# A change to a kernel

A Trainium2 kernel in Tile for eight cores. Each change is traced through the code before it is run; then its result is given, and at the end why.

## The inputs

From the reference program:

~~~python
D_MODEL = 1024
BATCH = 1
SEQ = 512
DEPTH = 1
N_Q_HEADS = 8
N_KV_HEADS = 2
HEAD_DIM = 64
ATTN_WIDTH = N_Q_HEADS * HEAD_DIM
WINDOW = 128
BLOCK = 128
CONV_WIDTH = D_MODEL - ATTN_WIDTH
CONV_K = 3
QKV_COLS = (N_Q_HEADS + 2 * N_KV_HEADS) * HEAD_DIM
IN_COLS = QKV_COLS + 3 * CONV_WIDTH
N_EXPERTS = 32
TOP_K = 4
D_FF = D_MODEL
SWIGLU_ALPHA = 1.702
SWIGLU_LIMIT = 7.0
MOE_BLOCK = 128
EPS = 1e-5
kernel_name = "hymba_conv_swa_sink_alibi_moe"
_drawn_inputs = setup_float32
def setup_float32(seed: int = 0) -> dict:
    key = jax.random.key(0)
    ks = jax.random.split(key, 16)
    f32 = jnp.float32
    nrm = lambda k, shape, scale: jax.random.normal(k, shape, f32) * scale
    return {
        'x': nrm(ks[0], (BATCH, SEQ, D_MODEL), 1.0),
        'g_mix': 1.0 + nrm(ks[1], (DEPTH, D_MODEL), 0.02),
        'w_in': nrm(ks[2], (DEPTH, D_MODEL, IN_COLS), D_MODEL ** -0.5),
        'conv_w': nrm(ks[3], (DEPTH, CONV_K, CONV_WIDTH), CONV_K ** -0.5),
        'sinks': nrm(ks[4], (DEPTH, N_Q_HEADS), 0.5),
        'g_attn_out': 1.0 + nrm(ks[5], (DEPTH, ATTN_WIDTH), 0.02),
        'g_conv_out': 1.0 + nrm(ks[6], (DEPTH, CONV_WIDTH), 0.02),
        'w_out': nrm(ks[7], (DEPTH, D_MODEL, D_MODEL), D_MODEL ** -0.5),
        'g_ffn': 1.0 + nrm(ks[8], (DEPTH, D_MODEL), 0.02),
        'w_router': nrm(ks[9], (DEPTH, D_MODEL, N_EXPERTS), D_MODEL ** -0.5),
        'b_router': nrm(ks[10], (DEPTH, N_EXPERTS), 0.01),
        'w1': nrm(ks[11], (DEPTH, N_EXPERTS, D_MODEL, 2 * D_FF), D_MODEL ** -0.5),
        'b1': nrm(ks[12], (DEPTH, N_EXPERTS, 2 * D_FF), 0.02),
        'w2': nrm(ks[13], (DEPTH, N_EXPERTS, D_FF, D_MODEL), D_FF ** -0.5),
        'b2': nrm(ks[14], (DEPTH, N_EXPERTS, D_MODEL), 0.02),
        'g_final': 1.0 + nrm(ks[15], (D_MODEL,), 0.02),
    }
def setup_float32(seed=0):
    import zlib
    import numpy as np
    out = dict(_drawn_inputs(seed))
    spreads = {}
    factors = {'b1': 6.77, 'b2': 7.859, 'g_final': 2.865}
    for name, (base, spread) in spreads.items():
        noise = np.random.default_rng([zlib.crc32(name.encode()), seed]).standard_normal(out[name].shape)
        drawn = base * np.exp(spread * noise) if base else spread * noise
        out[name] = __import__('jax').numpy.asarray(drawn.astype(out[name].dtype))
    for name, factor in factors.items():
        out[name] = (out[name] * factor).astype(out[name].dtype)
    return out
def setup_inputs():
    return {k: jnp.asarray(v).astype(jnp.bfloat16) for k, v in setup_float32(0).items()}
~~~

## The kernel

This version passes the check below.

~~~python
import math
import numpy as np
import ml_dtypes
import concourse.bass as bass
from concourse import mybir
from concourse import libnrt
AF = mybir.ActivationFunctionType
ALU = mybir.AluOpType
BF = mybir.dt.bfloat16
F32 = mybir.dt.float32
F16 = mybir.dt.float16
EPS = 1e-5
C = 96
ALL = [list(range(8))]
def input_shard_spec():
    ax = ("core_a", "core_b", "hbm")
    return {
        "sinks": (None, ax),
        "conv_w": (None, None, ax),
        "g_attn_out": (None, ax),
        "g_conv_out": (None, ax),
        "w1": (None, ax, None, None),
        "b1": (None, ax, None),
        "w2": (None, ax, None, None),
    }
def _slopes():
    t = np.zeros((8, 128), np.float32)
    for h in range(8):
        t[h] = -8.0 * 2.0 ** (-(h + 1.0))
    return t.reshape(1024, 1)
def kernel(tc, ins, outs):
    nc = tc.nc
    x, w_in, w_out = ins["x"], ins["w_in"], ins["w_out"]
    w1, w2 = ins["w1"], ins["w2"]
    stab = nc.inline_tensor(_slopes(), "stab")
    SYNC = mybir.DependencyInfo(mybir.DependencyClass.Sync, mybir.DependencyReason.DATA)
    with (
        tc.sbuf_pool(name="k", bufs=1) as pool,
        tc.sbuf_pool(name="w", bufs=10) as wpool,
        tc.sbuf_pool(name="d", bufs=2) as dp,
        tc.psum_pool(name="ps", bufs=1) as psp,
    ):
        def T(name, shape, dt=BF, p=pool, tag=None):
            return p.tile(list(shape), dt, name=name, tag=tag or name)
        cnt = [0]
        def P(tag, shape, dt=F32):
            cnt[0] += 1
            return psp.tile(list(shape), dt, name=f"p{cnt[0]}", tag=f"b{tag}")
        mix = T("mix", [128, 8, 128])
        mx = T("mx", [128, 8, 128])
        h_own = T("h_own", [128, 512])
        hall = T("hall", [128, 4, 1024])
        M = T("M", [64, 32])
        G = T("G", [64, 32])
        mkp = T("mkp", [128, 7, 4])
        Gm = T("Gm", [128, 4, 4])
        rs = T("rs", [128, 4, 1024])
        fo = T("fo", [128, 512])
        fin = hall[:].rearrange("p a (b f) -> p (a b) f", b=2)
        with tc.collective(
            replica_groups=ALL,
            shared_outs=[mx[:], hall[:], mkp[:], Gm[:], rs[:]],
            sems=10,
        ) as cc, tc.manual_schedule():
            xs = T("xs", [128, 4, 1024], BF, tag="xs")
            vt = T("vt", [32, 128])
            nc.vector.memset(vt[:], 0.0)
            vt2 = T("vt2", [72, 128])
            small = [
                (vt[0:8, :], ins["g_mix"][0].rearrange("(k p) -> k p", p=128)),
                (vt[8:11, 64:128], ins["conv_w"][0]),
                (vt[11:12, 0:64], ins["g_attn_out"][:, :]),
                (vt[11:12, 64:128], ins["g_conv_out"][:, :]),
            ]
            for t in range(4):
                nc.sync.dma_start(out=xs[:, t, :], in_=x[0, t * 128:(t + 1) * 128, :])
                if t == 1:
                    sp = nc.sync.partition_id()
                    q64 = sp * 64
                    kvo = (sp >> 2) * 64
                if t >= 1:
                    nc.sync.dma_start(out=small[t - 1][0], in_=small[t - 1][1])
            nc.sync.dma_start(out=small[3][0], in_=small[3][1])
            wi = T("wi", [128, 3, 8, 128])
            wv = w_in[0].rearrange("(k p) c -> p k c", p=128)
            slope = T("slope", [128, 1], F32)
            snk_b = T("snk_b", [128, 1])
            for g, (o0, o1) in enumerate(((q64, 1280 + q64), (512 + kvo, 1792 + q64), (640 + kvo, 768 + q64))):
                nc.sync.dma_start(out=wi[:, g, :, 0:64], in_=wv[:, :, bass.ds(o0, 64)])
                nc.sync.dma_start(out=wi[:, g, :, 64:128], in_=wv[:, :, bass.ds(o1, 64)])
                if g == 0:
                    nc.sync.dma_start(out=slope[:], in_=stab[bass.ds(sp * 128, 128), :])
                    nc.sync.dma_start(out=snk_b[:], in_=ins["sinks"][0:1, :].to_broadcast([128, 1]))
            nc.sync.dma_start(out=vt2[0:8, :], in_=ins["g_ffn"][0].rearrange("(k p) -> k p", p=128))
            nc.sync.dma_start(out=vt2[8:72, :], in_=ins["b1"][0].rearrange("e (j p) -> (e j) p", p=128))
            wo = T("wo", [128, 8, 1024], BF, tag="big")
            for cc0 in (0, 4):
                for hh in range(2):
                    r0 = hh * 512 + cc0 * 64
                    nc.sync.dma_start(
                        out=wo[hh * 64:hh * 64 + 64, cc0:cc0 + 4],
                        in_=w_out[0, r0:r0 + 256, :].rearrange("(c p) f -> p c f", p=64),
                    )
            xo = T("xo", [128, 512])
            gfb = T("gfb", [128, 512])
            gfin = T("gfin", [128, 512])
            wr = T("wr", [128, 8, 32])
            nc.sync.dma_start(out=wr[:], in_=ins["w_router"][0].rearrange("(k p) e -> p k e", p=128))
            for hh in range(2):
                cs = slice(hh * 512, hh * 512 + 512)
                rsl = slice(hh * 64, hh * 64 + 64)
                nc.sync.dma_start(out=xo[rsl, :], in_=x[0, bass.ds(q64, 64), cs])
                nc.sync.dma_start(out=gfb[rsl, :], in_=ins["g_ffn"][0:1, cs].to_broadcast([64, 512]))
            brb = T("brb", [64, 32])
            nc.sync.dma_start(out=brb[:], in_=ins["b_router"][0:1, :].to_broadcast([64, 32]))
            b2 = T("b2", [32, 1024])
            ahead = [4]
            wdma, todo, W1, W2 = [], [], {}, {}
            def plan():
                for e in range(4):
                    for ci in range(4):
                        W1[e, ci] = w = wpool.tile([128, 8, 2, 256], BF, name=f"w1_{e}_{ci}", tag="w")
                        for g in range(2):
                            c0 = g * 1024 + ci * 256
                            for kh in range(2):
                                yield (w[:, 4 * kh:4 * kh + 4, g, :],
                                       w1[0, e, kh * 512:kh * 512 + 512, c0:c0 + 256].rearrange("(k p) f -> p k f", p=128))
                    for n in range(2):
                        W2[e, n] = w = wpool.tile([128, 8, 512], BF, name=f"w2_{e}_{n}", tag="w")
                        if e == 3 and n == 1:
                            for ch in range(2):
                                for kh in range(2):
                                    c0 = ch * 256
                                    yield (w[:, 4 * kh:4 * kh + 4, c0:c0 + 256],
                                           w2[0, e, kh * 512:kh * 512 + 512, 512 + c0:768 + c0].rearrange("(k p) f -> p k f", p=128))
                        else:
                            for g in range(4):
                                yield (w[:, 2 * g:2 * g + 2, :],
                                       w2[0, e, g * 256:g * 256 + 256, n * 512:n * 512 + 512].rearrange("(k p) f -> p k f", p=128))
            pieces_left = plan()
            def push(n, after=None):
                for _ in range(n):
                    nxt = next(pieces_left, None)
                    if nxt is None:
                        return
                    i = nc.sync.dma_start(out=nxt[0], in_=nxt[1])
                    if len(wdma) >= ahead[0]:
                        tc.add_manual_dep(i.ins, wdma[-ahead[0]].ins.name, SYNC, reason="pace")
                    if after is not None:
                        tc.add_manual_dep(i.ins, after.ins.name, SYNC, reason="turn")
                        after = None
                    wdma.append(i)
            tiny = T("tiny", [128, 1], F32)
            mhalf = T("mhalf", [128, 2], F32)
            nc.gpsimd.memset(mhalf[:], -0.5)
            nc.scalar.activation(tiny[:], mhalf[:, 0:1], AF.Exp)
            warm = T("warm", [128, 512])
            nc.gpsimd.memset(warm[:], 0.0)
            dif = T("dif", [128, 128], F32)
            nc.gpsimd.iota(dif[:], pattern=[[-1, 128]], base=0, channel_multiplier=1, allow_small_or_imprecise_dtypes=True)
            idb = T("ident", [128, 128])
            idf = T("idf", [128, 128], F32)
            idh = T("idh", [128, 128], F16)
            nc.vector.tensor_scalar(out=idh[:], in0=dif[:], scalar1=0.0, scalar2=None, op0=ALU.is_equal)
            nc.vector.tensor_scalar(out=idb[:], in0=dif[:], scalar1=0.0, scalar2=None, op0=ALU.is_equal)
            ident = idb
            idb = idb[:]
            nc.vector.tensor_scalar(out=idf[:], in0=dif[:], scalar1=0.0, scalar2=None, op0=ALU.is_equal)
            upp_t = T("upp", [128, 128])
            nc.vector.tensor_scalar(out=upp_t[:], in0=dif[:], scalar1=0.0, scalar2=None, op0=ALU.is_le)
            upp = upp_t[:]
            pairf = T("pairf", [128, 128], F32)
            for o in (0, 64):
                nc.vector.tensor_tensor(out=pairf[:, o:o + 64], in0=idf[:, 0:64], in1=idf[:, 64:128], op=ALU.add)
            s16 = T("s16", [128, 16], F32)
            nc.vector.tensor_reduce(out=s16[:], in_=idf[:].rearrange("p (r q) -> p q r", q=16), axis=mybir.AxisListType.X, op=ALU.add)
            dist = T("dist", [128, 256], F32)
            nc.gpsimd.iota(dist[:], pattern=[[-1, 256]], base=128, channel_multiplier=1, allow_small_or_imprecise_dtypes=True)
            bia = T("bia", [128, 256], F32)
            pen = T("pen", [128, 256], F32)
            nc.vector.tensor_scalar(out=pen[:], in0=dist[:], scalar1=0.0, scalar2=-1e30, op0=ALU.is_lt, op1=ALU.mult)
            nc.vector.tensor_scalar(out=bia[:], in0=dist[:], scalar1=128.0, scalar2=-1e30, op0=ALU.is_ge, op1=ALU.mult)
            nc.vector.tensor_tensor(out=pen[:], in0=pen[:], in1=bia[:], op=ALU.add)
            iot = T("iot", [128, C])
            nc.gpsimd.iota(iot[:], pattern=[[1, C]], base=1, channel_multiplier=0, allow_small_or_imprecise_dtypes=True)
            iota = iot[:]
            upad = T("upad", [128, 514])
            nc.gpsimd.memset(upad[64:128, 0:2], 0.0)
            def late_consts():
                nc.gpsimd.memset(ones[:], 1.0)
                nc.gpsimd.memset(mkp[:, 0:3, :], 0.0)
                nc.gpsimd.memset(msk2[:], 0.0)
                nc.gpsimd.memset(msk2[0:64, 0:1], 1.0)
                nc.gpsimd.memset(msk2[64:128, 1:2], 1.0)
                nc.gpsimd.memset(selt[:], 0.0)
                nc.gpsimd.memset(s3[:], 0.0)
                for a in range(4):
                    nc.gpsimd.tensor_copy(out=selt[:, a, 16 * a:16 * a + 16], in_=s16[:])
            ones = T("ones", [128, 128])
            msk2 = T("msk2", [128, 2])
            mask2 = msk2[:]
            selt = T("selt", [128, 4, 64])
            sel = selt[:]
            s3 = T("s3", [128, 2], F32)
            def heat(n, bank=7):
                pw = P(bank, [128, 512])
                for _ in range(n):
                    nc.tensor.matmul(pw[:], lhsT=warm[:, 0:128], rhs=warm[:], start=True, stop=True)
            heat(6)
            vec1 = T("vec1", [128, 32], F32)
            vec = T("vec", [128, 72], F32)
            vecb = T("vecb", [128, 8])
            b1p = T("b1p", [128, 64], F32)
            snk = T("snk", [128, 1], F32)
            dg = T("dg", [128, 3, 64])
            def pow_half(name, m, n, width=1):
                r = T(name + "r", [n, width], F32)
                nc.gpsimd.tensor_tensor(out=r[:], in0=m, in1=mhalf[0:n, 0:width], op=ALU.pow)
                return r
            qkv = T("qkv", [128, 3, 512], F16)
            vn = T("vn", [128, 4, 64], F16)
            sb = T("sb", [128, 4, 257], F32)
            ssq = T("ssq", [128, 4], F32)
            junk = T("junk", [128, 1024])
            xT = T("xT", [128, 8, 512], F16, tag="xT")
            xn, rx = {}, {}
            junkv = T("junkv", [128, 1024])
            def norm_sq(t):
                if t == 1:
                    nc.vector.tensor_tensor_reduce(
                        out=junkv[:], in0=xs[:, t, :], in1=xs[:, t, :], scale=1.0, scalar=0.0,
                        op0=ALU.mult, op1=ALU.add, accum_out=ssq[:, t:t + 1])
                else:
                    nc.scalar.activation(junk[:], xs[:, t, :], AF.Square, accum_out=ssq[:, t:t + 1])
                m = T(f"m{t}", [128, 1], F32)
                nc.gpsimd.tensor_scalar(out=m[:], in0=ssq[:, t:t + 1], scalar1=1.0 / 1024, scalar2=EPS, op0=ALU.mult, op1=ALU.add)
                rx[t] = pow_half(f"r{t}", m[:], 128)
            def norm_x(t):
                xn[t] = T("xn", [128, 1024], F16, dp)
                nc.vector.tensor_scalar(out=xn[t][:], in0=xs[:, t, :], scalar1=rx[t][:, 0:1], scalar2=None, op0=ALU.mult)
            def norm_b(t):
                for half in range(2):
                    pt = P((2 * t + half) % 4, [128, 4, 128], F16)
                    for k in range(4):
                        kk = half * 4 + k
                        nc.tensor.transpose(pt[:, k, :], xn[t][:, kk * 128:(kk + 1) * 128], idh[:])
                    dst = xT[:, half * 4:half * 4 + 4, t * 128:(t + 1) * 128]
                    if half == 0:
                        nc.scalar.activation(dst, pt[:], AF.Copy)
                    else:
                        nc.vector.tensor_copy(out=dst, in_=pt[:])
            def fold(g, eng):
                eng.tensor_tensor(out=wi[:, g].bitcast(F16), in0=wi[:, g], in1=vecb[:].unsqueeze(2).to_broadcast([128, 8, 128]), op=ALU.mult)
            def gemm(g, th):
                for k in range(8):
                    nc.tensor.matmul(pg3[g][:, th * 256:th * 256 + 256], lhsT=wi[:, g, k, :].bitcast(F16), rhs=xT[:, k, th * 256:th * 256 + 256], start=(k == 0), stop=(k == 7))
            norm_sq(0)
            norm_sq(1)
            norm_sq(2)
            pv = P(6, [128, 32], BF)
            nc.tensor.transpose(pv[:], vt[:], idb[0:32, 0:32])
            nc.vector.tensor_copy(out=vec1[:], in_=pv[:])
            nc.vector.tensor_copy(out=vecb[:], in_=vec1[:, 0:8])
            heat(2)
            norm_x(0)
            norm_x(1)
            norm_b(0)
            heat(1)
            norm_sq(3)
            norm_x(2)
            norm_b(1)
            heat(1)
            fold(0, nc.vector)
            norm_x(3)
            norm_b(2)
            norm_b(3)
            fold(1, nc.gpsimd)
            fold(2, nc.vector)
            nc.vector.tensor_copy(out=snk[:], in_=snk_b[:])
            nc.vector.scalar_tensor_tensor(out=bia[:], in0=dist[:], scalar=slope[:, 0:1], in1=pen[:], op0=ALU.mult, op1=ALU.add)
            for k in range(3):
                nc.gpsimd.tensor_scalar(out=dg[64:128, k, :], in0=ident[64:128, 64:128], scalar1=vec1[64:128, 8 + k:9 + k], scalar2=None, op0=ALU.mult)
            nc.gpsimd.tensor_copy(out=sb[:, :, 256:257], in_=snk[:].unsqueeze(1).to_broadcast([128, 4, 1]))
            pg3 = [P(4 + g, [128, 512]) for g in range(3)]
            gemm(0, 0)
            gemm(0, 1)
            nc.scalar.activation(qkv[:, 0, :], pg3[0][:], AF.Copy)
            gemm(1, 0)
            gemm(1, 1)
            nc.vector.tensor_copy(out=qkv[:, 1, :], in_=pg3[1][:])
            gemm(2, 0)
            hi = slice(64, 128)
            pss = [P(0, [128, 2, 256]), P(1, [128, 2, 256])]
            for n in range(4):
                s0, s1 = n * 128, n * 128 + 128
                j0 = 128 if n == 0 else 0
                k0 = s0 if n == 0 else s0 - 128
                nc.tensor.matmul(pss[n // 2][:, n % 2, j0:256], lhsT=qkv[0:64, 0, s0:s1], rhs=qkv[0:64, 1, k0:s1], start=True, stop=True)
            gemm(2, 1)
            nc.gpsimd.tensor_tensor(out=upad[hi, 2:514], in0=qkv[hi, 0, :], in1=qkv[hi, 1, :], op=ALU.mult)
            pes, dens, pTs, pns = {}, {}, {}, {}
            def soft_a(n):
                j0 = 128 if n == 0 else 0
                ps = pss[n // 2][:, n % 2]
                mm = T(f"mm{n}", [128, 1], F32)
                nc.vector.tensor_tensor_reduce(
                    out=sb[:, n, j0:256], in0=ps[:, j0:256], in1=bia[:, j0:256], scale=0.125, scalar=snk[:, 0:1],
                    op0=ALU.add, op1=ALU.max, accum_out=mm[:])
                nm = T(f"nm{n}", [128, 1], F32)
                nc.vector.tensor_scalar(out=nm[:], in0=mm[:], scalar1=-1.0, scalar2=None, op0=ALU.mult)
                pes[n] = T(f"pe{n}", [128, 257], F16)
                dens[n] = T(f"den{n}", [128, 1], F32)
                nc.scalar.activation(pes[n][:, j0:257], sb[:, n, j0:257], AF.Exp, bias=nm[:, 0:1], accum_out=dens[n][:])
            def soft_b(n):
                j0 = 128 if n == 0 else 0
                rden = T(f"rden{n}", [128, 1], F32)
                nc.vector.reciprocal(out=rden[:], in_=dens[n][:])
                pns[n] = T("pn", [128, 256], F16, dp)
                nc.vector.tensor_scalar(out=pns[n][:, j0:256], in0=pes[n][:, j0:256], scalar1=rden[:, 0:1], scalar2=None, op0=ALU.mult)
            def soft_c(n):
                j0 = 128 if n == 0 else 0
                pp = P((3, 7, 5, 0)[n], [128, 256], F16)
                for j in ([1] if n == 0 else [0, 1]):
                    nc.tensor.transpose(pp[:, j * 128:j * 128 + 128], pns[n][:, j * 128:j * 128 + 128], idh[:])
                pTs[n] = T(f"pT{n}", [128, 256], F16)
                if n == 3:
                    nc.vector.tensor_copy(out=pTs[n][:, j0:256], in_=pp[:, j0:256])
                else:
                    nc.scalar.activation(pTs[n][:, j0:256], pp[:, j0:256], AF.Copy)
            soft_a(0)
            soft_a(1)
            nc.scalar.activation(qkv[:, 2, :], pg3[2][:], AF.Copy)
            soft_b(0)
            soft_a(2)
            po = P(2, [128, 4, 64], F16)
            for n in range(4):
                nc.tensor.transpose(po[:, n, :], qkv[0:64, 2, n * 128:n * 128 + 128], idh[0:64, 0:64])
            nc.scalar.activation(vn[:], po[:], AF.Copy)
            py = P(4, [128, 512])
            for k in range(3):
                nc.tensor.matmul(py[hi, :], lhsT=dg[hi, k, :], rhs=upad[hi, k:k + 512], start=(k == 0), stop=(k == 2))
            soft_b(1)
            soft_a(3)
            soft_c(0)
            soft_c(1)
            soft_b(2)
            cm = T("cm", [128, 512], F32)
            cmv = cm[hi, :].rearrange("p (s t) -> p s t", s=8)
            nc.vector.tensor_tensor(out=cm[hi, :], in0=py[hi, :], in1=qkv[hi, 2, :], op=ALU.mult)
            nc.gpsimd.tensor_scalar(out=mix[hi, :, 0:64], in0=cmv, scalar1=vec1[hi, 11:12], scalar2=None, op0=ALU.mult)
            soft_b(3)
            soft_c(2)
            soft_c(3)
            pq = P(1, [64, 512])
            for n in range(4):
                js = [1] if n == 0 else [0, 1]
                for j in js:
                    nc.tensor.matmul(pq[:, n * 128:n * 128 + 128], lhsT=vn[:, n - 1 + j, :], rhs=pTs[n][:, j * 128:j * 128 + 128], start=(j == js[0]), stop=(j == 1))
            pqv = pq[:].rearrange("p (s t) -> p s t", s=8)
            nc.scalar.activation(mix[hi, :, 64:128], cmv, AF.Square)
            nc.scalar.activation(mix[0:64, :, 64:128], pqv, AF.Square)
            nc.vector.tensor_scalar(out=mix[0:64, :, 0:64].bitcast(F16), in0=pqv, scalar1=vec1[0:64, 11:12], scalar2=None, op0=ALU.mult)
            push(14)
            i = cc.remote_dma_broadcast_einops(mx[:], mix[:], remote_sem=cc.sems[0], rearrange="R p S t -> S p R t")
            push(14)
            cc.wait_inc(cc.sems[0], i, acquire=[mx[:]])
            pv2 = P(6, [128, 72], BF)
            nc.tensor.transpose(pv2[:], vt2[:], idb[0:72, 0:72])
            nc.vector.tensor_copy(out=vec[:], in_=pv2[:])
            heat(10)
            late_consts()
            nc.gpsimd.tensor_scalar(out=b1p[:], in0=vec[:, 8:72], scalar1=1.0, scalar2=None, op0=ALU.add)
            pA = P(2, [128, 512])
            pC = P(3, [128, 512])
            psq = P(4, [128, 2])
            for hh in range(2):
                for c_ in range(8):
                    nc.tensor.matmul(psq[64 * hh:64 * hh + 64, :], lhsT=mx[:, c_, 64:128], rhs=mask2, start=(c_ == 0), stop=(c_ == 7))
            for c in range(8):
                for rr, pp in ((0, pA), (1, pC)):
                    for hh in range(2):
                        lh = mx[64 * rr:64 * rr + 64, c, 0:64]
                        nc.tensor.matmul(
                            pp[64 * hh:64 * hh + 64, :], lhsT=lh if rr else lh.bitcast(F16),
                            rhs=wo[64 * rr:64 * rr + 64, c, 512 * hh:512 * hh + 512], start=(c == 0), stop=(c == 7))
            sq2 = T("sq2", [128, 2], F32)
            nc.vector.tensor_scalar(out=sq2[:], in0=psq[:], scalar1=1.0 / 512, scalar2=EPS, op0=ALU.mult, op1=ALU.add)
            wrf = T("wrf", [128, 8, 32], F32)
            nc.vector.tensor_tensor(
                out=wrf[:], in0=wr[:], in1=vec[:, 0:8].unsqueeze(2).to_broadcast([128, 8, 32]), op=ALU.mult)
            rac = pow_half("rac", sq2[:], 128, 2)
            x1 = T("x1", [128, 512], F32)
            xc = T("xc", [128, 512], F32)
            nc.scalar.activation(xc[:], pC[:], AF.Copy, scale=rac[:, 1:2])
            nc.vector.scalar_tensor_tensor(out=x1[:], in0=pA[:], scalar=rac[:, 0:1], in1=xo[:], op0=ALU.mult, op1=ALU.add)
            nc.vector.tensor_tensor(out=x1[:], in0=x1[:], in1=xc[:], op=ALU.add)
            s2 = T("s2", [128, 1], F32)
            nc.scalar.activation(junk[:, 0:512], x1[:], AF.Square, accum_out=s2[:])
            px = P(5, [128, 4, 128])
            for j in range(4):
                nc.tensor.transpose(px[:, j, :], x1[:, j * 128:j * 128 + 128], idf[:])
            pz = P(6, [128, 1])
            nc.tensor.matmul(pz[:], lhsT=pairf[:], rhs=s2[:], start=True, stop=True)
            m2 = T("m2", [128, 1], F32)
            nc.vector.tensor_scalar(out=m2[:], in0=pz[:], scalar1=1.0 / 1024, scalar2=EPS, op0=ALU.mult, op1=ALU.add)
            r2 = pow_half("r2_", m2[:], 128)
            x1T = T("x1T", [128, 4, 128], F32)
            nc.scalar.activation(x1T[:], px[:], AF.Copy)
            nc.vector.scalar_tensor_tensor(out=h_own[:], in0=x1[:], scalar=r2[:, 0:1], in1=gfb[:], op0=ALU.mult, op1=ALU.mult)
            def send_h(hh):
                i = cc.remote_dma_broadcast_einops(
                    hall[:, :, 512 * hh:512 * hh + 512], h_own[64 * hh:64 * hh + 64, :], remote_sem=cc.sems[1 + hh],
                    repeat="R (a q) f -> S (R q) a f", sizes={"a": 4, "q": 16})
                cc.wait_inc(cc.sems[1 + hh], i, acquire=[hall[:, :, 512 * hh:512 * hh + 512]])
            send_h(0)
            pl = P(6, [64, 32])
            for j in range(8):
                hh, jj = divmod(j, 4)
                nc.tensor.matmul(pl[:], lhsT=x1T[:, jj, 64 * hh:64 * hh + 64], rhs=wrf[:, j, :], start=(j == 0), stop=(j == 7))
            lg = T("lg", [64, 32], F32)
            nc.vector.scalar_tensor_tensor(out=lg[:], in0=pl[:], scalar=r2[0:64, 0:1], in1=brb[:], op0=ALU.mult, op1=ALU.add)
            m8 = T("m8", [64, 8], F32)
            nc.vector.max(out=m8[:], in_=lg[:])
            nc.vector.tensor_scalar(out=M[:], in0=lg[:], scalar1=m8[:, 3:4], scalar2=None, op0=ALU.is_ge)
            i = cc.remote_dma_broadcast_einops(
                mkp[:, 3:7, :], M[:], remote_sem=cc.sems[3], rearrange="R (a q) (S e) -> S (R q) a e", sizes={"a": 4, "q": 16})
            cc.wait_inc(cc.sems[3], i, acquire=[mkp[:, 3:7, :]])
            send_h(1)
            push(12)
            for hh in range(2):
                cs = slice(hh * 512, hh * 512 + 512)
                nc.sync.dma_start(out=gfin[hh * 64:hh * 64 + 64, :], in_=ins["g_final"][cs].unsqueeze(0).to_broadcast([64, 512]))
            nc.sync.dma_start(out=b2[:], in_=ins["b2"][0])
            nm0 = T("nm0", [64, 1], F32)
            nc.vector.tensor_scalar(out=nm0[:], in0=m8[:, 0:1], scalar1=-1.0, scalar2=None, op0=ALU.mult)
            eg = T("eg", [64, 32], F32)
            nc.scalar.activation(eg[:], lg[:], AF.Exp, bias=nm0[:, 0:1])
            tiny2 = T("tiny2", [64, 1], F32)
            nc.scalar.activation(tiny2[:], eg[:, 0:1], AF.Sigmoid)
            em = T("em", [64, 32], F32)
            sg_ = T("sg_", [64, 1], F32)
            nc.vector.scalar_tensor_tensor(
                out=em[:], in0=lg[:], scalar=m8[:, 3:4], in1=eg[:], op0=ALU.is_ge, op1=ALU.mult, accum_out=sg_[:])
            rg = T("rg", [64, 1], F32)
            nc.vector.reciprocal(out=rg[:], in_=sg_[:])
            nc.vector.tensor_scalar(out=G[:], in0=em[:], scalar1=rg[:, 0:1], scalar2=None, op0=ALU.mult)
            i = cc.remote_dma_broadcast_einops(
                Gm[:], G[:], remote_sem=cc.sems[4], rearrange="R (a q) (S e) -> S (R q) a e", sizes={"a": 4, "q": 16})
            cc.wait_inc(cc.sems[4], i, acquire=[Gm[:]])
            mk = mkp[:, 3:7, :]
            pc = P(7, [128, 4, 4])
            nc.tensor.matmul(pc[:], lhsT=upp, rhs=mk, start=True, stop=False)
            for a in range(1, 4):
                nc.tensor.matmul(pc[:], lhsT=ones[:], rhs=mkp[:, 3 - a:7 - a, :], start=False, stop=(a == 3))
            pos = T("pos", [128, 4, 4], F32)
            nc.vector.tensor_tensor(out=pos[:], in0=pc[:], in1=mk, op=ALU.mult)
            Pe, PGT = {}, {}
            pgt_all = T("pgt_all", [C, 4, 4, 128], BF, tag="sb")
            Gf = T("Gf", [128, 4, 4], F32)
            GT = T("GT", [32, 64])
            def build_p(e):
                p_ = T("Pe", [128, 4, C], BF, dp)
                for a in range(4):
                    nc.vector.tensor_scalar(out=p_[:, a, :], in0=iota, scalar1=pos[:, a, e:e + 1], scalar2=None, op0=ALU.is_equal)
                Pe[e] = p_
            pgs = {}
            def build_g(e):
                pgs[e] = pg = T("pg", [128, 4, C], BF, dp)
                for a in range(4):
                    nc.vector.tensor_scalar(out=pg[:, a, :], in0=iota, scalar1=pos[:, a, e:e + 1], scalar2=Gf[:, a, e:e + 1], op0=ALU.is_equal, op1=ALU.mult)
            def turn_g(e):
                pg = pgs[e]
                pt = P(6, [C, 4, 128], BF)
                for a in range(4):
                    nc.tensor.transpose(pt[:, a, :], pg[:, a, :], idb)
                g_ = pgt_all[:, e]
                nc.scalar.activation(g_, pt[:], AF.Copy)
                PGT[e] = g_
            def gather(e):
                xg = T("xg", [128, 8, C], BF, dp)
                for half in range(2):
                    pg = P((0, 7)[half], [128, 4, C])
                    for kk in range(4):
                        k = half * 4 + kk
                        for a in range(4):
                            nc.tensor.matmul(pg[:, kk, :], lhsT=hall[:, a, k * 128:k * 128 + 128], rhs=Pe[e][:, a, :], start=(a == 0), stop=(a == 3))
                    if half:
                        nc.scalar.activation(xg[:, 4:8], pg[:], AF.Copy)
                    else:
                        nc.vector.tensor_copy(out=xg[:, 0:4], in_=pg[:])
                return xg
            hb = [0]
            def ffn1(e, xg, extra=()):
                aT = T("aT", [128, 8, C], BF, dp)
                for ci in range(4):
                    if e == 3:
                        comb(ci)
                    hb[0] += 1
                    ph = P(1 + hb[0] % 3, [128, 4, C])
                    for q in range(4):
                        g, jj = divmod(q, 2)
                        for k in range(8):
                            nc.tensor.matmul(ph[:, q, :], lhsT=W1[e, ci][:, k, g, jj * 128:jj * 128 + 128], rhs=xg[:, k, :], start=(k == 0), stop=(k == 7))
                    push(4)
                    gl = T("gl", [128, 2, C], F32, dp)
                    ln = T("ln", [128, 2, C], F32, dp)
                    for jj in range(2):
                        b = e * 16 + 2 * ci + jj
                        nc.vector.tensor_scalar(out=gl[:, jj], in0=ph[:, jj], scalar1=vec[:, 8 + b:9 + b], scalar2=7.0, op0=ALU.add, op1=ALU.min)
                    sg = T("sg", [128, 2, C], F32, dp)
                    nc.scalar.activation(sg[:], gl[:], AF.Sigmoid, scale=1.702)
                    for jj in range(2):
                        b = e * 16 + 2 * ci + jj
                        nc.vector.tensor_scalar(out=ln[:, jj], in0=ph[:, 2 + jj], scalar1=b1p[:, b + 8:b + 9], scalar2=8.0, op0=ALU.add, op1=ALU.min)
                    nc.vector.scalar_tensor_tensor(out=ln[:], in0=ln[:], scalar=-6.0, in1=gl[:], op0=ALU.max, op1=ALU.mult)
                    nc.gpsimd.tensor_tensor(out=aT[:, 2 * ci:2 * ci + 2, :], in0=ln[:], in1=sg[:], op=ALU.mult)
                    for f in extra[ci:ci + 1]:
                        f()
                return aT
            def comb(a):
                for n in range(2):
                    pk = P(6 + n, [128, 512])
                    for f in range(3):
                        nc.tensor.matmul(pk[:], lhsT=PGT[f][:, a, :], rhs=ysb[0:C, f, n * 512:n * 512 + 512], start=(f == 0), stop=(f == 2))
                    dst = accp[:, a, n * 512:n * 512 + 512]
                    if n:
                        nc.scalar.activation(dst, pk[:], AF.Copy)
                    else:
                        nc.vector.tensor_copy(out=dst, in_=pk[:])
            def gates():
                nc.vector.tensor_copy(out=Gf[:], in_=Gm[:])
                pgt = P(6, [32, 64], BF)
                nc.tensor.transpose(pgt[:], G[:], idb[0:64, 0:64])
                nc.vector.tensor_copy(out=GT[:], in_=pgt[:])
            accp = T("accp", [128, 4, 1024], BF, tag="xT")
            part = T("part", [128, 4, 1024], BF, tag="big")
            ysb = T("ysb", [128, 4, 1024], BF, tag="xs")
            def ffn2(e, aT, c0, w, bank, split=False):
                py = P(bank, [C, w])
                n, o = divmod(c0, 512)
                for f in range(8):
                    nc.tensor.matmul(py[:], lhsT=aT[:, f, :], rhs=W2[e, n][:, f, o:o + w], start=(f == 0), stop=(f == 7))
                if n:
                    nc.vector.tensor_copy(out=ysb[0:C, e, c0:c0 + w], in_=py[:])
                else:
                    nc.scalar.activation(ysb[0:C, e, c0:c0 + w], py[:], AF.Copy)
            build_p(0)
            xg = gather(0)
            for e in range(4):
                ex = [lambda e=e: build_p(e + 1) if e < 3 else None,
                      lambda e=e: gates() if e == 0 else build_g(e) if e < 3 else None,
                      lambda e=e: build_g(0) if e == 0 else build_g(3) if e == 2 else None]
                aT = ffn1(e, xg, ex)
                if e < 3:
                    xg = gather(e + 1)
                    turn_g(e)
                    if e == 2:
                        turn_g(3)
                    for n in range(2):
                        ffn2(e, aT, n * 512, 512, 4 + n)
                        push(4)
            x2 = T("x2", [128, 512], F32, tag="cm")
            xg2 = T("xg2", [128, 512], F32, tag="xc")
            pieces = [(0, 512), (512, 256), (768, 256)]
            def evac(k, dst, src):
                if k % 2:
                    nc.scalar.activation(dst, src, AF.Copy)
                else:
                    nc.vector.tensor_copy(out=dst, in_=src)
            late, banks = {}, {}
            def inject(pi):
                c0, w = pieces[pi]
                per = 512 // w
                banks[pi] = []
                for a in range(4):
                    if a % per == 0:
                        banks[pi].append(P(((4, 5, 6, 7), (2, 3), (4, 5))[pi][a // per], [128, per, w]))
                    late[pi, a] = banks[pi][-1][:, a % per]
                    nc.tensor.matmul(late[pi, a], lhsT=idb, rhs=accp[:, a, c0:c0 + w], start=(a % per == 0), stop=False, skip_group_check=True)
            def last(ks, fs):
                for pi in ks:
                    c0, w = pieces[pi]
                    n, o = divmod(c0, 512)
                    for f in fs:
                        nc.tensor.matmul(pys[pi], lhsT=aT[:, f, :], rhs=W2[3, n][:, f, o:o + w], start=(f == 0), stop=(f == 7), skip_group_check=True)
            def keep(pi):
                c0, w = pieces[pi]
                evac(0 if pi else 1, ysb[0:C, 3, c0:c0 + w], pys[pi])
            def finish(pi):
                c0, w = pieces[pi]
                for a in range(4):
                    nc.tensor.matmul(late[pi, a], lhsT=PGT[3][:, a, :], rhs=ysb[0:C, 3, c0:c0 + w], start=False, stop=True, skip_group_check=True)
                    per = 512 // w
                    if a % per == per - 1:
                        b = a // per
                        evac(b, part[:, b * per:b * per + per, c0:c0 + w], banks[pi][b][:])
                i = cc.remote_dma_broadcast_einops(
                    rs[:, :, c0:c0 + w], part[:, :, c0:c0 + w], remote_sem=cc.sems[5 + pi], rearrange="R (S q) a f -> S (R q) a f")
                cc.wait_inc(cc.sems[5 + pi], i, acquire=[rs[:, :, c0:c0 + w]])
            def reduce(pi):
                c0, w = pieces[pi]
                hh, o = divmod(c0, 512)
                rr = slice(64 * hh, 64 * hh + 64)
                z = P((6, 7, 0)[pi], [128, 512])
                zs = z[rr, o:o + w]
                nc.tensor.matmul(zs, lhsT=GT[:], rhs=b2[:, c0:c0 + w], start=True, stop=False)
                for a in range(4):
                    nc.tensor.matmul(zs, lhsT=sel[:, a, :], rhs=rs[:, a, c0:c0 + w], start=False, stop=(a == 3))
                xx = x2[rr, o:o + w]
                nc.vector.tensor_tensor(out=xx, in0=zs, in1=x1[rr, o:o + w], op=ALU.add)
                nc.scalar.activation(junk[rr, o:o + w], xx, AF.Square, accum_out=s3[rr, (1 if pi == 2 else 0):(2 if pi == 2 else 1)])
                nc.gpsimd.tensor_tensor(out=xg2[rr, o:o + w], in0=xx, in1=gfin[rr, o:o + w], op=ALU.mult)
            y0, y1 = P(0, [C, 512]), P(1, [C, 2, 256])
            pys = [y0[:], y1[:, 0], y1[:, 1]]
            inject(0)
            last((0,), range(6))
            inject(1)
            last((0,), (6, 7))
            keep(0)
            last((1,), range(8))
            keep(1)
            finish(0)
            last((2,), range(8))
            keep(2)
            finish(1)
            inject(2)
            finish(2)
            reduce(0)
            reduce(1)
            pzs = P(1, [128, 1])
            nc.tensor.matmul(pzs[:], lhsT=pairf[:], rhs=s3[:, 0:1], start=True, stop=False)
            reduce(2)
            nc.tensor.matmul(pzs[:], lhsT=pairf[:], rhs=s3[:, 1:2], start=False, stop=True)
            m3 = T("m3_", [128, 1], F32)
            nc.vector.tensor_scalar(out=m3[:], in0=pzs[:], scalar1=1.0 / 1024, scalar2=EPS, op0=ALU.mult, op1=ALU.add)
            r3 = pow_half("r3_", m3[:], 128)
            nc.scalar.activation(fo[:, 0:192], xg2[:, 0:192], AF.Copy, scale=r3[:, 0:1])
            nc.vector.tensor_scalar(out=fo[:, 192:512], in0=xg2[:, 192:512], scalar1=r3[:, 0:1], scalar2=None, op0=ALU.mult)
            for arm in tc.SwitchCoreId([mybir.EngineType.Pool], n=128):
                r = arm.logical % 8
                base = arm.logical - r
                tgt = libnrt.CoreAddress.from_physical(libnrt.logical_to_physical_core_id(base, arm.node_id_4))
                cc.remote_dma(
                    fin[:, r, :], fo[:], remote_sem=cc.sems[8 + r // 4], pid=tgt.pnc, routing_id=arm.pa.rid,
                    dma_engine_mask=libnrt.get_dma_mask_from_physical(
                        int(arm) % 128, libnrt.logical_to_physical_core_id(base, arm.node_id_4)))
                if r == 0:
                    for die in range(2):
                        total = sum(
                            libnrt.get_dma_mask_from_physical(
                                libnrt.logical_to_physical_core_id(base + v, arm.node_id_4), int(arm) % 128).bit_count()
                            for v in range(4 * die, 4 * die + 4))
                        cc.wait_inc(cc.sems[8 + die], total, acquire=[fin[:, 4 * die:4 * die + 4]])
        for die in range(2):
            for hh in range(2):
                nc.sync.dma_start(
                    out=outs[0][0, 256 * die:256 * die + 256, hh * 512:hh * 512 + 512].rearrange("(r t) f -> t r f", t=64),
                    in_=fin[64 * hh:64 * hh + 64, 4 * die:4 * die + 4])
~~~

## The check

Each version is built for the chip and then run in the instruction-level simulator with its race detector on. The run must end, and the outputs must be finite and agree with the reference within bounds. A version can fail by a data race, a semaphore race, a deadlock, NaN or inf, wrong values, a read of memory that it has not written, or a refusal by the build. The simulator fills memory that was never written with NaN and refuses most reads of bytes that still belong to an earlier tile. Tile gives a tile its slot at its first write; tiles of one tag take their slots in the order in which the code first writes them, while other ready work may be reordered; a deadlock over slots is found when the kernel is built.

## Change 1, to the kernel above

~~~diff
--- before.py
+++ after.py
@@ -104,13 +104,12 @@
             xo = T("xo", [128, 512])
             gfb = T("gfb", [128, 512])
             gfin = T("gfin", [128, 512])
+            row1 = T("row1", [1, 1024], BF, tag="junkv")
+            nc.sync.dma_start(out=row1[:], in_=ins["g_ffn"][:, :])
             wr = T("wr", [128, 8, 32])
             nc.sync.dma_start(out=wr[:], in_=ins["w_router"][0].rearrange("(k p) e -> p k e", p=128))
             for hh in range(2):
-                cs = slice(hh * 512, hh * 512 + 512)
-                rsl = slice(hh * 64, hh * 64 + 64)
-                nc.sync.dma_start(out=xo[rsl, :], in_=x[0, bass.ds(q64, 64), cs])
-                nc.sync.dma_start(out=gfb[rsl, :], in_=ins["g_ffn"][0:1, cs].to_broadcast([64, 512]))
+                nc.sync.dma_start(out=xo[hh * 64:hh * 64 + 64, :], in_=x[0, bass.ds(q64, 64), hh * 512:hh * 512 + 512])
             brb = T("brb", [64, 32])
             nc.sync.dma_start(out=brb[:], in_=ins["b_router"][0:1, :].to_broadcast([64, 32]))
             b2 = T("b2", [32, 1024])
@@ -187,7 +186,6 @@
             upad = T("upad", [128, 514])
             nc.gpsimd.memset(upad[64:128, 0:2], 0.0)
             def late_consts():
-                nc.gpsimd.memset(ones[:], 1.0)
                 nc.gpsimd.memset(mkp[:, 0:3, :], 0.0)
                 nc.gpsimd.memset(msk2[:], 0.0)
                 nc.gpsimd.memset(msk2[0:64, 0:1], 1.0)
@@ -197,6 +195,12 @@
                 for a in range(4):
                     nc.gpsimd.tensor_copy(out=selt[:, a, 16 * a:16 * a + 16], in_=s16[:])
             ones = T("ones", [128, 128])
+            nc.gpsimd.memset(ones[:], 1.0)
+            def spread(row, dst, bank):
+                pb = P(bank, [128, 512])
+                for hh in range(2):
+                    nc.tensor.matmul(pb[64 * hh:64 * hh + 64, :], lhsT=ones[0:1, 0:64], rhs=row[0:1, 512 * hh:512 * hh + 512], start=True, stop=True)
+                nc.scalar.activation(dst[:], pb[:], AF.Copy)
             msk2 = T("msk2", [128, 2])
             mask2 = msk2[:]
             selt = T("selt", [128, 4, 64])
@@ -367,7 +371,8 @@
             pv2 = P(6, [128, 72], BF)
             nc.tensor.transpose(pv2[:], vt2[:], idb[0:72, 0:72])
             nc.vector.tensor_copy(out=vec[:], in_=pv2[:])
-            heat(10)
+            spread(row1, gfb, 5)
+            heat(9)
             late_consts()
             nc.gpsimd.tensor_scalar(out=b1p[:], in0=vec[:, 8:72], scalar1=1.0, scalar2=None, op0=ALU.add)
             pA = P(2, [128, 512])
@@ -427,9 +432,8 @@
             cc.wait_inc(cc.sems[3], i, acquire=[mkp[:, 3:7, :]])
             send_h(1)
             push(12)
-            for hh in range(2):
-                cs = slice(hh * 512, hh * 512 + 512)
-                nc.sync.dma_start(out=gfin[hh * 64:hh * 64 + 64, :], in_=ins["g_final"][cs].unsqueeze(0).to_broadcast([64, 512]))
+            row2 = T("row2", [1, 1024], BF, tag="cm")
+            nc.sync.dma_start(out=row2[:], in_=ins["g_final"][:].unsqueeze(0))
             nc.sync.dma_start(out=b2[:], in_=ins["b2"][0])
             nm0 = T("nm0", [64, 1], F32)
             nc.vector.tensor_scalar(out=nm0[:], in0=m8[:, 0:1], scalar1=-1.0, scalar2=None, op0=ALU.mult)
@@ -454,8 +458,9 @@
                 nc.tensor.matmul(pc[:], lhsT=ones[:], rhs=mkp[:, 3 - a:7 - a, :], start=False, stop=(a == 3))
             pos = T("pos", [128, 4, 4], F32)
             nc.vector.tensor_tensor(out=pos[:], in0=pc[:], in1=mk, op=ALU.mult)
-            Pe, PGT = {}, {}
-            pgt_all = T("pgt_all", [C, 4, 4, 128], BF, tag="sb")
+            Pe = {}
+            pgt = T("pgt", [128, 3, 4, 128], BF, tag="sb")
+            pgall = T("pgall", [128, 4, 384])
             Gf = T("Gf", [128, 4, 4], F32)
             GT = T("GT", [32, 64])
             def build_p(e):
@@ -463,19 +468,32 @@
                 for a in range(4):
                     nc.vector.tensor_scalar(out=p_[:, a, :], in0=iota, scalar1=pos[:, a, e:e + 1], scalar2=None, op0=ALU.is_equal)
                 Pe[e] = p_
-            pgs = {}
+            spots = {
+                0: [(0, 96, 0)],
+                1: [(64, 32, 96), (0, 64, 128)],
+                2: [(0, 64, 192), (64, 32, 352)],
+                3: [(0, 96, 256)],
+            }
             def build_g(e):
-                pgs[e] = pg = T("pg", [128, 4, C], BF, dp)
+                for s0, w, c0 in spots[e]:
+                    for a in range(4):
+                        nc.vector.tensor_scalar(
+                            out=pgall[:, a, c0:c0 + w], in0=iota[:, s0:s0 + w], scalar1=pos[:, a, e:e + 1], scalar2=Gf[:, a, e:e + 1],
+                            op0=ALU.is_equal, op1=ALU.mult)
+            def turn_g(b):
+                pt = P(6, [128, 4, 128], BF)
                 for a in range(4):
-                    nc.vector.tensor_scalar(out=pg[:, a, :], in0=iota, scalar1=pos[:, a, e:e + 1], scalar2=Gf[:, a, e:e + 1], op0=ALU.is_equal, op1=ALU.mult)
-            def turn_g(e):
-                pg = pgs[e]
-                pt = P(6, [C, 4, 128], BF)
-                for a in range(4):
-                    nc.tensor.transpose(pt[:, a, :], pg[:, a, :], idb)
-                g_ = pgt_all[:, e]
-                nc.scalar.activation(g_, pt[:], AF.Copy)
-                PGT[e] = g_
+                    nc.tensor.transpose(pt[:, a, :], pgall[:, a, 128 * b:128 * b + 128], idb)
+                nc.scalar.activation(pgt[:, b], pt[:], AF.Copy)
+            def evac(k, dst, src):
+                if k % 2:
+                    nc.scalar.activation(dst, src, AF.Copy)
+                else:
+                    nc.vector.tensor_copy(out=dst, in_=src)
+            def keep_y(e, src, c0, w, k):
+                for s0, n_, r0 in spots[e]:
+                    b, o = divmod(r0, 128)
+                    evac(k, ysb[o:o + n_, b, c0:c0 + w], src[s0:s0 + n_])
             def gather(e):
                 xg = T("xg", [128, 8, C], BF, dp)
                 for half in range(2):
@@ -517,33 +535,31 @@
                     for f in extra[ci:ci + 1]:
                         f()
                 return aT
+            late, banks = {}, {0: []}
             def comb(a):
-                for n in range(2):
-                    pk = P(6 + n, [128, 512])
-                    for f in range(3):
-                        nc.tensor.matmul(pk[:], lhsT=PGT[f][:, a, :], rhs=ysb[0:C, f, n * 512:n * 512 + 512], start=(f == 0), stop=(f == 2))
-                    dst = accp[:, a, n * 512:n * 512 + 512]
-                    if n:
-                        nc.scalar.activation(dst, pk[:], AF.Copy)
-                    else:
-                        nc.vector.tensor_copy(out=dst, in_=pk[:])
+                pk = P(4 + a, [128, 1, 512])
+                banks[0].append(pk)
+                late[0, a] = pk[:, 0]
+                for b in range(2):
+                    nc.tensor.matmul(pk[:, 0], lhsT=pgt[:, b, a, :], rhs=ysb[:, b, 0:512], start=(b == 0), stop=False, skip_group_check=True)
+                pk = P(0, [128, 512])
+                for b in range(2):
+                    nc.tensor.matmul(pk[:], lhsT=pgt[:, b, a, :], rhs=ysb[:, b, 512:1024], start=(b == 0), stop=(b == 1))
+                evac(a, accp[:, a, :], pk[:])
             def gates():
                 nc.vector.tensor_copy(out=Gf[:], in_=Gm[:])
                 pgt = P(6, [32, 64], BF)
                 nc.tensor.transpose(pgt[:], G[:], idb[0:64, 0:64])
                 nc.vector.tensor_copy(out=GT[:], in_=pgt[:])
-            accp = T("accp", [128, 4, 1024], BF, tag="xT")
+            accp = T("accp", [128, 4, 512], BF, tag="xT")
             part = T("part", [128, 4, 1024], BF, tag="big")
-            ysb = T("ysb", [128, 4, 1024], BF, tag="xs")
+            ysb = T("ysb", [128, 3, 1024], BF, tag="xs")
             def ffn2(e, aT, c0, w, bank, split=False):
                 py = P(bank, [C, w])
                 n, o = divmod(c0, 512)
                 for f in range(8):
                     nc.tensor.matmul(py[:], lhsT=aT[:, f, :], rhs=W2[e, n][:, f, o:o + w], start=(f == 0), stop=(f == 7))
-                if n:
-                    nc.vector.tensor_copy(out=ysb[0:C, e, c0:c0 + w], in_=py[:])
-                else:
-                    nc.scalar.activation(ysb[0:C, e, c0:c0 + w], py[:], AF.Copy)
+                keep_y(e, py, c0, w, n)
             build_p(0)
             xg = gather(0)
             for e in range(4):
@@ -553,30 +569,23 @@
                 aT = ffn1(e, xg, ex)
                 if e < 3:
                     xg = gather(e + 1)
-                    turn_g(e)
-                    if e == 2:
-                        turn_g(3)
+                    for b in ((), (0,), (1, 2))[e]:
+                        turn_g(b)
                     for n in range(2):
                         ffn2(e, aT, n * 512, 512, 4 + n)
                         push(4)
             x2 = T("x2", [128, 512], F32, tag="cm")
             xg2 = T("xg2", [128, 512], F32, tag="xc")
             pieces = [(0, 512), (512, 256), (768, 256)]
-            def evac(k, dst, src):
-                if k % 2:
-                    nc.scalar.activation(dst, src, AF.Copy)
-                else:
-                    nc.vector.tensor_copy(out=dst, in_=src)
-            late, banks = {}, {}
             def inject(pi):
                 c0, w = pieces[pi]
                 per = 512 // w
                 banks[pi] = []
                 for a in range(4):
                     if a % per == 0:
-                        banks[pi].append(P(((4, 5, 6, 7), (2, 3), (4, 5))[pi][a // per], [128, per, w]))
+                        banks[pi].append(P((None, (2, 3), (4, 5))[pi][a // per], [128, per, w]))
                     late[pi, a] = banks[pi][-1][:, a % per]
-                    nc.tensor.matmul(late[pi, a], lhsT=idb, rhs=accp[:, a, c0:c0 + w], start=(a % per == 0), stop=False, skip_group_check=True)
+                    nc.tensor.matmul(late[pi, a], lhsT=idb, rhs=accp[:, a, c0 - 512:c0 - 512 + w], start=(a % per == 0), stop=False, skip_group_check=True)
             def last(ks, fs):
                 for pi in ks:
                     c0, w = pieces[pi]
@@ -585,11 +594,11 @@
                         nc.tensor.matmul(pys[pi], lhsT=aT[:, f, :], rhs=W2[3, n][:, f, o:o + w], start=(f == 0), stop=(f == 7), skip_group_check=True)
             def keep(pi):
                 c0, w = pieces[pi]
-                evac(0 if pi else 1, ysb[0:C, 3, c0:c0 + w], pys[pi])
+                keep_y(3, pys[pi], c0, w, 0 if pi else 1)
             def finish(pi):
                 c0, w = pieces[pi]
                 for a in range(4):
-                    nc.tensor.matmul(late[pi, a], lhsT=PGT[3][:, a, :], rhs=ysb[0:C, 3, c0:c0 + w], start=False, stop=True, skip_group_check=True)
+                    nc.tensor.matmul(late[pi, a], lhsT=pgt[:, 2, a, :], rhs=ysb[:, 2, c0:c0 + w], start=False, stop=True, skip_group_check=True)
                     per = 512 // w
                     if a % per == per - 1:
                         b = a // per
@@ -612,9 +621,8 @@
                 nc.gpsimd.tensor_tensor(out=xg2[rr, o:o + w], in0=xx, in1=gfin[rr, o:o + w], op=ALU.mult)
             y0, y1 = P(0, [C, 512]), P(1, [C, 2, 256])
             pys = [y0[:], y1[:, 0], y1[:, 1]]
-            inject(0)
+            inject(1)
             last((0,), range(6))
-            inject(1)
             last((0,), (6, 7))
             keep(0)
             last((1,), range(8))
@@ -651,8 +659,9 @@
                                 libnrt.logical_to_physical_core_id(base + v, arm.node_id_4), int(arm) % 128).bit_count()
                             for v in range(4 * die, 4 * die + 4))
                         cc.wait_inc(cc.sems[8 + die], total, acquire=[fin[:, 4 * die:4 * die + 4]])
-        for die in range(2):
+        for r0, r1 in ((0, 1), (1, 4), (4, 8)):
             for hh in range(2):
+                hs = slice(64 * hh, 64 * hh + 64)
                 nc.sync.dma_start(
-                    out=outs[0][0, 256 * die:256 * die + 256, hh * 512:hh * 512 + 512].rearrange("(r t) f -> t r f", t=64),
-                    in_=fin[64 * hh:64 * hh + 64, 4 * die:4 * die + 4])
+                    out=outs[0][0, 64 * r0:64 * r1, hh * 512:hh * 512 + 512].rearrange("(r t) f -> t r f", t=64),
+                    in_=fin[hs, r0:r1] if r0 else fo[hs].unsqueeze(1))
~~~

### Trace

1. The diff, hunk by hunk.
 - `row1` [1,1024] BF, tag "junkv", is loaded on the SP queue. The two `gfb` broadcast loads go; the `xo` loads stay.
 - The memset of `ones` moves out of `late_consts`. `spread` is defined: two matmuls into a PSUM bank and an ACT copy.
 - `spread(row1, gfb, 5)` is added after the wait on `sems[0]`; `heat(10)` becomes `heat(9)`.
 - The two `gfin` loads go; `row2` [1,1024], tag "cm", is loaded.
 - Per-expert `PGT` becomes three packed blocks `pgt` (tag "sb") and `pgall`, placed by `spots`. `evac` and `keep_y` are defined here.
 - `comb` leaves columns 0:512 open in banks 4 to 7 and evacuates columns 512:1024 through bank 0. `accp` and `ysb` shrink.
 - `turn_g` is called per block, `inject(0)` goes and `inject(1)` comes earlier. `finish` uses block 2.
 - The output is stored in three pieces, the first from `fo`.

2. `row1`: who shares tag "junkv"? The pool is `tc.sbuf_pool(name="k", bufs=1)`, and `T` uses `tag or name`. `junkv = T("junkv", [128, 1024])` gives no tag, so its tag is also "junkv". There are two tiles and one slot. The first write of `row1` is `nc.sync.dma_start(out=row1[:], ...)` among the input loads. The first write of `junkv` is in `norm_sq(1)`: `tensor_tensor_reduce(out=junkv[:], ..., accum_out=ssq[:, t:t + 1])`. In code order the load of `row1` comes first, so `row1` takes the slot and `junkv` must wait for its release.

3. When is `row1` released? After its last reader, the matmuls in `spread(row1, gfb, 5)`: `rhs=row[0:1, 512 * hh:512 * hh + 512]`. That call is written after `cc.wait_inc(cc.sems[0], ...)`, far below `norm_sq(1)`. Can those matmuls run while the DVE is held at `norm_sq(1)`? Under `tc.manual_schedule()` the TensorE work above them includes `norm_b(1)`, which transposes `xn[1]`. `xn[1]` comes from `norm_x(1)` with `rx[1]`, which needs `m1`, which needs `ssq[:, 1:2]`, which only the held `tensor_tensor_reduce` writes. Under this manual schedule TensorE issues its instructions in the order in which the kernel wrote them, so the matmuls of `spread` stay behind those of `norm_b(1)`.

4. Does some line break this ring? `ones` is now set early on Pool, so that operand does not matter. Moving `spread` ahead would need reordering of PE, but even its bank needs care: bank 5 holds `pg3[1]`, whose tile is written by `gemm(1, 0)` and read into `qkv`, then `pp` of `soft_c(2)`, before the bank 5 tile of `spread`. By the tag order on "b5", the tile of `spread` is the later one, and `gemm(1, 0)` reads `xT`, which needs all four `norm_b`. So the ring closes through bank order as well: `norm_sq(1)` waits for the slot of `row1`; the slot waits for `spread`; `spread` waits for `gemm` and `norm_b(1)`; these wait for `norm_sq(1)`. It involves no timing.

5. `row2`: tag "cm", after `cm`, whose readers are the gpsimd scale and the ACT square, both finished before the first exchange. `x2` follows in that tag. Nothing reads `row2`, so its release follows its load. The slot order is sound.

6. `gfin`: who writes it now? The two loads are removed and `spread` is called only with `gfb`. No printed line writes `gfin`, yet `reduce` reads `in1=gfin[rr, o:o + w]`. This is a second fault: a read of memory never written.

7. `spots`: do the rows cover 384? Expert 0 takes 0 to 95, expert 1 96 to 127 and 128 to 191, expert 2 192 to 255 and 352 to 383, expert 3 256 to 351. They are complete and disjoint. `turn_g(0)` follows `build_g(0)` and `build_g(1)`; `turn_g(1)` and `turn_g(2)` follow `build_g(2)` and `build_g(3)` at e = 2. `keep_y` writes from partitions 64:96 to 96:128 or 0:64 to 64:128, quadrant starts with one tensor input from PSUM. The VectorE page of the Trainium skill treats input and output start quadrants separately, so a shift merely holds the instruction. The suspicion closes.

8. Open groups in banks 4 to 7: `comb(a)` starts at b = 0 and leaves stop False; `finish(0)` adds block 2. Between them TensorE uses banks 1, 2, 3 for `ph`, 0 for the second half, then 2, 3, 0, 1 for `inject(1)` and `last`. Bank 4 is taken by `inject(2)` only after `finish(0)`, and bank 6 by `reduce(0)` later. The accumulation bits stay as `comb` left them. `banks[0][b][:]` is [128,1,512], matching the `part` slice. `inject(1)` reads `accp` columns 0:256 and `inject(2)` 256:512, all written by `comb`.

9. Output: on the base core r = 0, so its own `fo` equals `fin[:, 0]`. `fo[hs].unsqueeze(1)` is [64,1,512], the shape of the one-row rearrange. The pieces (1,4) and (4,8) cover the rest, and both acquires remain. This closes.

10. Weighing: the packed gates and the early banks hold. Two faults stand. The ring over the one "junkv" slot is certain on every order and, as a slot cycle, is found when the kernel is built, at the second norm. The missing write of `gfin` is the second fault. The forecast is a deadlock over the slot shared by `row1` and `junkv`.

Verdict before the run: it deadlocks (chance of passing: 2 in 100).

### Result

The version deadlocked.

~~~text
concourse.bass_interp.DeadlockException: Deadlock detected!
Tile junkv_221 (needed by I-227, InstCustomDveAnt from kernel.py::234) is waiting for a slot of tag 'junkv' (without tag= or offset=, a tile's tag is its name) of pool 'k' (bufs=1); all of that tag's slots are held by row1_156.
If the tiles on a line above must be live at the same time, raise bufs= for their tag or give some of them another tag.
Core 0, ins I-229, InstTensorScalarPtr from kernel.py::240 deadlocked waiting for instruction I-227, InstCustomDveAnt from kernel.py::234 to complete in instruction I-229
Core 0, ins I-231, InstTensorTensor from kernel.py::222 deadlocked waiting for instruction I-229, InstTensorScalarPtr from kernel.py::240 to complete in instruction I-231
Core 0, ins I-234, InstTensorScalarPtr from kernel.py::240 deadlocked waiting for instruction I-231, InstTensorTensor from kernel.py::222 to start in instruction I-234
Core 0, ins I-236, InstTensorTensor from kernel.py::222 deadlocked waiting for instruction I-234, InstTensorScalarPtr from kernel.py::240 to complete in instruction I-236
Core 0, ins I-239, InstTensorCopy from kernel.py::266 deadlocked waiting for instruction I-227, InstCustomDveAnt from kernel.py::234 to start in instruction I-239
Core 0, ins I-240, InstTensorCopy from kernel.py::267 deadlocked waiting for instruction I-239, InstTensorCopy from kernel.py::266 to complete in instruction I-240
Core 0, ins I-245, InstTensorScalarPtr from kernel.py::244 deadlocked waiting for instruction I-240, InstTensorCopy from kernel.py::267 to start in instruction I-245
Core 0, ins I-247, InstTensorScalarPtr from kernel.py::244 deadlocked waiting for instruction I-231, InstTensorTensor from kernel.py::222 to complete in instruction I-247
Core 0, ins I-247, InstTensorScalarPtr from kernel.py::244 deadlocked waiting for instruction I-245, InstTensorScalarPtr from kernel.py::244 to start in instruction I-247
Core 0, ins I-249, InstMatmult from kernels/tile_own_e423
~~~

## Trying a fix

Steps 2 to 4 found it: `junkv_221`, needed by I-227, waits for `row1_156`; I-229 and the rest queue behind. `row1` needs a slot untouched until `spread`; `x1T` is written afterwards and has 2048 bytes. Step 6's missing `gfin` write goes into `gates`, before `x2` takes "cm".

~~~diff
--- before.py
+++ after.py
@@ -105,5 +105,5 @@
             gfb = T("gfb", [128, 512])
             gfin = T("gfin", [128, 512])
-            row1 = T("row1", [1, 1024], BF, tag="junkv")
+            row1 = T("row1", [1, 1024], BF, tag="x1T")
             nc.sync.dma_start(out=row1[:], in_=ins["g_ffn"][:, :])
             wr = T("wr", [128, 8, 32])
@@ -552,4 +552,5 @@
                 nc.tensor.transpose(pgt[:], G[:], idb[0:64, 0:64])
                 nc.vector.tensor_copy(out=GT[:], in_=pgt[:])
+                spread(row2, gfin, 5)
             accp = T("accp", [128, 4, 512], BF, tag="xT")
             part = T("part", [128, 4, 1024], BF, tag="big")
~~~

`junkv` gets its slot alone, and `x1T` waits only for matmuls that precede it. No slot grows. The second `spread` finds bank 5 free between `px` and the `py` of `ffn2`; the load of `row2` precedes, on its queue, the weight loads that wait for expert matmuls. It releases "cm" before `x2`. What remains is a fault hidden in the packed rows or open groups, which steps 7 to 9 support. Chance of passing: 88 in 100.

The patched version passed the check.

The patched version passes the check; it was not run on a chip. The run confirms the two edits together and tests neither alone. The patch cures both faults and keeps the whole change. The new slot wait adds no order: the transposes behind `x1T` already follow the matmuls of `spread(row1, gfb, 5)` on TensorE. A tag of its own for `row1` is another place to mend, at 2048 more bytes per partition, untried.

## Why change 1 failed

In a pool with `bufs=1`, tiles of one tag take turns in the order of their first writes in the code, and a tile without `tag=` or `offset=` has its name as tag. Before the change `junkv` was alone in its tag, so `norm_sq(1)` waited for no slot.

The second fault has its own rule: a load that is taken out needs another writer before its tile is read. Two loads wrote `gfin` before the change.

On a chip. The build stops while the instructions are being ordered, so no program exists and nothing reaches a chip.

The trace in hindsight. Steps 2 and 3 decided it: one slot, `row1` first, and a last reader that needs `norm_sq(1)`. The message confirms the pair of tiles and shows part of the chain, but as printed does not reach `spread`.

Step 4 is false in "reads `xT`, which needs all four `norm_b`". `gemm(1, 0)` reads columns 0:256, written by `norm_b(0)` and `norm_b(1)`; `gemm(1, 1)` needs the other two. The ring stands without this.

Step 7 argues the partition shift for VectorE only, while `evac` sends odd `k` to ScalarE. The patched version contains those lines and passes. Its words "a shift merely holds the instruction" are also inexact: by the page that it cites, an instruction is held when a start quadrant differs from that of an earlier instruction's input or output, not because its own input and output start in different quadrants.

Step 6's unwritten `gfin` is real in the printed code, but the failing version never reached that read, since the build stopped first. The patched version writes it in `gates`, so no run shows what the missing write alone would have done.

To carry over. When a new tile borrows a tag in a `bufs=1` pool, list every tile of that tag, untagged tiles of that name included. Check that no access to the tile written first, read or write, depends on the next tile's first write, counting engine order as a dependency. When a change removes a load, check that something else still writes its tile before it is read.
